# A change to a kernel

A Trainium2 kernel in raw Bass. Each change is traced through the code before it is run; then its result is given, and at the end why.

## The inputs

From the reference program:

~~~python
D_MODEL = 1024
BATCH = 1
SEQ = 512
DEPTH = 2
N_MIXERS = 4
D_FF = 2816
NORM_EPS = 1e-6
N_SUBLAYERS = 3
N_ADA = 3 * N_SUBLAYERS
POOL_WINDOWS = (2, 4, 8, 16)
POOL_GROUP = D_MODEL // len(POOL_WINDOWS)
POOL_MAX_W = max(POOL_WINDOWS)
FOX_HEADS = 16
FOX_HEAD_DIM = D_MODEL // FOX_HEADS
FOX_BLOCK = 128
S5_GROUP = 16
S5_GROUPS = D_MODEL // S5_GROUP
S5_STATE = 64
S5_DT_MIN = 1e-3
S5_DT_MAX = 1e-1
CONV_WIDTH = 3
LAYERS_PER_MIXER = tuple(len(range(m, DEPTH, N_MIXERS)) for m in range(N_MIXERS))
HEAD_DIM = 64
A_HEADS = 8
B_HEADS = 4
DILATED_CONFIGS = ((128, 1), (512, 4), (2048, 16))
MAX_WINDOW = 2048
Q_BLOCK = 128
A_WIDTH = A_HEADS * HEAD_DIM
B_QK_WIDTH = B_HEADS * 2 * HEAD_DIM
B_V_WIDTH = B_HEADS * 2 * HEAD_DIM
ATTN_IN = 3 * A_WIDTH + 2 * B_QK_WIDTH + B_V_WIDTH
ATTN_OUT = A_WIDTH + B_V_WIDTH
ATTN_SPLITS = (A_WIDTH, 2 * A_WIDTH, 3 * A_WIDTH, 3 * A_WIDTH + B_QK_WIDTH, 3 * A_WIDTH + 2 * B_QK_WIDTH)
LRU_WIDTH = D_MODEL
LRU_BLOCKS = 8
def setup_inputs(seed=0):
    out = dict(first_inputs(seed))
    for name, value in second_inputs(seed + 1).items():
        if name != "x":
            out[name + "_2"] = value
    return out
def setup_inputs(seed=0):
    import zlib
    import numpy as np
    out = dict(_drawn_inputs(seed))
    spreads = {}
    factors = {'norm_g': 3.893,
     'pool_scale': 3.228,
     'fox_q_gain': 8.0,
     'fox_k_gain': 8.0,
     'attn_norm_2': 3.626,
     'a_q_norm_2': 32.708,
     'a_k_norm_2': 40.372,
     'b_q_norm_2': 7.292,
     'b_k_norm_2': 7.352,
     'b_sub_norm_2': 157.857,
     'b_lam_q1_2': 32.448,
     'b_lam_k1_2': 200.0,
     'rec_norm_2': 20.439,
     'rec_conv_b_2': 13.783,
     'rec_gate_a_b_2': 58.646,
     'rec_gate_x_b_2': 57.278,
     'ffn_norm_2': 18.45,
     'ffn_conv_b_2': 31.924}
    for name, (base, spread) in spreads.items():
        noise = np.random.default_rng([zlib.crc32(name.encode()), seed]).standard_normal(out[name].shape)
        drawn = base * np.exp(spread * noise) if base else spread * noise
        out[name] = __import__('jax').numpy.asarray(drawn.astype(out[name].dtype))
    for name, factor in factors.items():
        out[name] = (out[name] * factor).astype(out[name].dtype)
    return out
~~~

## The kernel

This version passes the check below. Parts that the changes do not touch are left out, as marked.

~~~python
from contextlib import ExitStack
import numpy as np
import concourse.bass as bass
from concourse import mybir
F32, F32R, BF16, I32 = mybir.dt.float32, mybir.dt.float32r, mybir.dt.bfloat16, mybir.dt.int32
ALU = mybir.AluOpType
ACT = mybir.ActivationFunctionType
S, D, KT = 512, 1024, 8
DFF, FFN2 = 2816, 3072
NSUB = 6
ADA = 3 * D
EPS = 1e-6
RING = 4
HEADS, HD = 16, 64
MASKED = -1e30
RSQRT_SEED = float(0x5F3759DF)
SEG = [0, 128, 384, 768, 1280]
QORDER = (0, 2, 1, 3)
SUM_SLOT, LAST_SLOT = 3, 2
PIECE = 768
NPIECE = ADA // PIECE
LOG1P = [1 / 3, 1 / 5, 1 / 7, 1 / 9, 1 / 11, 1 / 13, 1 / 15]
_COLS = [("c", KT), ("adab", NSUB * 24), ("ng", NSUB * KT), ("pscale", KT), ("attn_norm", KT), ("rec_norm", KT),
# ... lines 24 to 26 left out
COL, NCOL = {}, 0
# ... lines 28 to 50 left out
    at = dict(c=0, g=0, n=0, x=0, e=0, cv=0, q=0, a=0, o=0)
    plan = []
    for kind, f in seq:
        st = dict(f, kind=kind, **at)
        plan.append(st)
        add = dict(c=0, g=0, n=0, x=0, e=0, cv=0, q=0, a=0, o=0)
# ... lines 57 to 82 left out
    for st, after in zip(plan, plan[1:] + [None]):
        st["next"] = after if after is not None and after["kind"] == "norm" else None
    return plan, at["c"]
def chunks_to(nt, t):
    return ((t + 1) * nt + 7) // 8
def build(nc, A, out, upto=None):
    plan, NCH = make_plan(upto)
    ctx = ExitStack()
    with ctx:
        def sb(name, shape, dt=F32, at=None):
            return (at or ctx).enter_context(nc.sbuf_tensor(name, shape, dt))
        def sem(name):
            return ctx.enter_context(nc.semaphore(name))
# ... lines 96 to 98 left out
        X = sb("X", [128, KT, S])
        HH = sb("HH", [128, KT, S], F32R)
        HL = sb("HL", [128, KT, S], F32R)
        with ExitStack() as hidden:
            AH = sb("AH", [128, 12, S], F32R, hidden)
            AL = sb("AL", [128, 12, S], F32R, hidden)
        arena = sb("arena", [128, 12 * 1024])
        acc = sb("acc", [128, 2, ADA])
        piece = sb("piece", [128, 2, PIECE])
        with ExitStack() as temps:
            WK = sb("WK", [128, 4, S], F32, temps)
            SG = sb("SG", [128, 2, S], F32, temps)
            PR = sb("PR", [128, 2, S], F32, temps)
            HT = sb("HT", [128, 2, S], F32, temps)
            PADS = sb("PADS", [128, 2, S + 16], F32, temps)
            sb("spare", [128, 224], F32, temps)
        SP_ = sb("SP_", [128, 2, 1280])
        PTS = sb("PTS", [128, 10, 128])
        TB = sb("TB", [128, 2, 1280])
# ... lines 118 to 124 left out
        mod = sb("mod", [128, NSUB, 24])
# ... lines 126 to 130 left out
        NM = sb("NM", [128, 2, 4])
        Z = sb("Z", [128, 4, 4])
        rz = sb("rz", [128, 2, 4])
        QB = arena[:, 0:4096].rearrange("p (k t) -> p k t", k=KT)
        KB = arena[:, 4096:8192].rearrange("p (k t) -> p k t", k=KT)
        VB = arena[:, 8192:12288].rearrange("p (k c) -> p k c", k=4)
        XIN = QB.rearrange("p k t -> p (k t)").rearrange("p (a c) -> p a c", a=4)
        ADA0 = arena[:, 4096:12288].rearrange("p (a c) -> p a c", a=4)
        OT = acc[:, 0, 0:1024].rearrange("p (s q w) -> p s q w", s=2, q=4)
        OTMP = acc[:, 0, 1024:1536].rearrange("p (q w) -> p q w", q=4)
        acc_tiles = acc[:, :, :].rearrange("p a c -> p (a c)").rearrange("p (k t) -> p k t", k=12)
        spare_tiles = piece[:, :, :].rearrange("p a c -> p (a c)").rearrange("p (k t) -> p k t", k=3)
        def lru_r(t):
            o = (4096 if t < 4 else 10240) + 512 * (t % 4)
            return arena[:, o:o + 512]
        def lru_i(t):
            return acc_tiles[:, t, :]
        def lru_t(t):
            return (SG if t % 4 < 2 else PR)[:, t % 2, :]
        def lru_a(t):
            return spare_tiles[:, t % 2, :]
        lru_x = spare_tiles[:, 2, :]
        def gelu_at(i):
            return acc_tiles[:, 8:12, :] if i == 0 else WK[:, :, :]
        PS = [ctx.enter_context(nc.psum_tensor(f"PS{i}", [128, 4, 512], F32)) for i in range(2)]
        def attend_bank(b, g):
            return PS[(g + b // 4) % 2][:, b % 4, :]
        negcum = nc.dram_tensor("negcum", (HEADS, S), F32, kind="Internal").ap()
        raw_full = [sem(f"raw_full{r}") for r in range(RING)]
        hi_done, lo_done, chunk_used, bank_free = sem("hi_done"), sem("lo_done"), sem("chunk_used"), sem("bank_free")
# ... lines 161 to 168 left out
        ht_done, hh_done, h_ready, vec_step, act_step = (sem("ht_done"), sem("hh_done"), sem("h_ready"),
                                                         sem("vec_step"), sem("act_step"))
# ... lines 171 to 178 left out
        pv_done, pv_read, sub_normed, o_turned, o_hi, o_ready = (sem("pv_done"), sem("pv_read"), sem("sub_normed"), sem("o_turned"), sem("o_hi"),
                                                    sem("o_ready"))
        lam_dot, lam_exp, sp_neg, sp_exp = sem("lam_dot"), sem("lam_exp"), sem("sp_neg"), sem("sp_exp")
        pad_done, pool_out = sem("pad_done"), sem("pool_out")
        rc_base, rc_tap, rc_hi, rc_ready, gelu_done = (sem("rc_base"), sem("rc_tap"), sem("rc_hi"), sem("rc_ready"),
                                                       sem("gelu_done"))
        rc_conv, gates_done, tanh_done, exp_done, t_read = (sem("rc_conv"), sem("gates_done"), sem("tanh_done"),
# ... lines 186 to 190 left out
        def P(name, i=0, n=1):
            c = COL[name] + i
            return par[:, c:c + n]
        def attn_scales(fox):
            return [0, 0, 1, 1] if fox else [2, 3, 4, 5]
        def qk_dst(fox, i):
            if fox:
                return (QB if i < 2 else KB)[:, 4 * (i % 2):4 * (i % 2) + 4, :]
            return (QB if i % 2 == 0 else KB)[:, 4 * (i // 2):4 * (i // 2) + 4, :]
# ... lines 200 to 207 left out
            def load(c, slot):
                sp.dma_start(raw[:, slot, :], A["stream"][c, :, :]).then_inc(raw_full[slot], 16)
# ... lines 210 to 231 left out
        def _(pl):
            pl.memset(ones[:, :], 1.0).then_inc(const_done, 1)
            pl.wait_ge(par_in, 64)
            pl.wait_ge(cond_done, 1)
            pl.wait_ge(ada0_step, 5)
            nsub = sum(1 for st in plan if st["kind"] == "norm" and st["s"] is not None)
            pieces = [(0, k, 2 * D + q * 512, 512) for k in range(KT) for q in range(2)]
            pieces += [(s, k, q * PIECE, PIECE) for s in range(1, nsub) for k in range(KT) for q in range(NPIECE)]
            def load_piece(m):
                if m >= 2:
                    pl.wait_ge(pool_step, 2 * (m - 1))
                s, k, c, n = pieces[m]
                layer, sub = s // 3, s % 3
                pl.dma_start(piece[:, m % 2, 0:n], A["ada_w"][layer, k * 128:(k + 1) * 128, sub * ADA + c:sub * ADA + c + n])\
                    .then_inc(piece_in[m % 2], 16)
            for m in range(2):
                load_piece(m)
            for m, (s, k, c, n) in enumerate(pieces):
                if k == 0 and c == 0 and s >= 2:
                    pl.wait_ge(ada_sum, 2 * (s - 1))
                w, a = piece[:, m % 2, 0:n], acc[:, s % 2, c:c + n]
                pl.wait_ge(piece_in[m % 2], 16 * (m // 2 + 1))
                pl.tensor_tensor(w, w, cond[:, k:k + 1].broadcast_to((128, n)), ALU.mult).then_inc(pool_step, 1)
                pl.wait_ge(pool_step, 2 * m + 1)
                if k == 0:
                    pl.tensor_copy(a, w).then_inc(pool_step, 1)
                else:
                    pl.tensor_tensor(a, a, w, ALU.add).then_inc(pool_step, 1)
                if k == KT - 1 and c + n == ADA:
                    pl.wait_ge(pool_step, 2 * m + 2)
                    pl.sem_inc(ada_ready, 1)
                if m + 2 < len(pieces):
                    load_piece(m + 2)
            for st in plan:
                if st["kind"] == "attend":
                    if st["fox"]:
                        pl.wait_ge(cum_done, 1)
                        pl.dma_start(negcum, HT[0:HEADS, 0, :]).then_inc(cum_out, 16)
                        pl.wait_ge(cum_out, 16)
                    for h in range(HEADS):
                        a = st["a"] + h
                        if h >= 2:
                            pl.wait_ge(s_ready, 4 * (a - 1))
                        elif h == 0:
                            pl.wait_ge(qk_done, 2 * (st["q"]))
                        if st["fox"]:
                            pl.dma_start(TB[:, a % 2, 0:S], negcum[h:h + 1, :].broadcast_to((128, S)))\
                                .then_inc(bias_in[a % 2], 16)
                        else:
                            hh = h if h < 8 else 8 + (h - 8) // 2
                            pl.dma_start(TB[:, a % 2, :], A["alibi"][hh, :, :]).then_inc(bias_in[a % 2], 16)
                if st["kind"] == "rec":
                    for t in range(KT):
                        pl.wait_ge(rc_ready, t + 1)
                        if t >= 1:
                            pl.wait_ge(ix_done, 2 * t)
                        pl.tensor_tensor(lru_x, AH[:, t, :].bitcast(F32), AL[:, t, :].bitcast(F32), ALU.add)\
                            .then_inc(ix_done, 1)
                        pl.wait_ge(gates_done, 2 * t + 2)
                        pl.wait_ge(ix_done, 2 * t + 1)
                        pl.tensor_tensor(lru_i(t), lru_i(t), lru_x, ALU.mult).then_inc(ix_done, 1)
        @block.scalar
        def _(act):
            at = dict(split=0)
            F = nc.scalar.activation
            def split(c, dc=0):
                r = c % RING
                act.wait_ge(raw_full[r], dc * 4 + 16 * (c // RING + 1))
                if c >= RING:
                    act.wait_ge(chunk_used, dc + (c + 1 - RING))
                F(wh[:, r, :], raw[:, r, :], ACT.Copy).then_inc(hi_done, 1)
            def split_until(n):
                while at["split"] < min(n, NCH):
                    split(at["split"])
                    at["split"] += 1
            def split_loop(n, dc):
                for c in range(at["split"], at["split"] + n):
                    split(c, dc)
            act.wait_ge(par_in, 64)
            F(cond[:, :], P("c", 0, KT), ACT.Silu).then_inc(cond_done, 1)
            F(identb[:, :], ident[:, :], ACT.Copy).then_inc(const_done, 1)
            F(maskb[:, :], maskf[:, :], ACT.Copy).then_inc(const_done, 1)
            act.wait_ge(sp_neg, 1)
            F(sp4[:, 1, :], sp4[:, 0, :], ACT.Exp).then_inc(sp_exp, 1)
            act.wait_ge(lam_dot, 1)
            F(lam[:, 2:4], lam[:, 0:2], ACT.Exp).then_inc(lam_exp, 1)
            def square(nm, k):
                n = nm["n"]
                if k % 4 < 3:
                    act.wait_ge(x_ready, nm["x"] - 6 + (k // 4) * 3 + k % 4 + 1)
                else:
                    act.wait_ge(bank_free, nm["g"] - 1 + k // 4)
                if 3 <= k <= 6:
                    act.wait_ge(sq_added, 6 * n + k - 2)
                slot = SUM_SLOT if k == 0 else LAST_SLOT if k == 7 else (k - 1) % 2
                F(WK[:, slot, :], X[:, k, :], ACT.Square).then_inc(sq_ready, 1)
            def tilewise_tail(st, c, nt):
                nm = st["next"]
                for t in range(4):
                    split_until(c + chunks_to(nt, t) + RING - 1)
                    if nm:
                        for k in (range(4) if t == 0 else ()):
                            square(nm, k)
                        square(nm, 4 + t)
                split_until(c + nt // 2 + RING)
            def head_exp(a, i):
                for m, qt in enumerate(QORDER):
                    act.wait_ge(s_ready, 4 * a + m + 1)
                    if m == 0 and i >= 4:
                        act.wait_ge(pv_read, a - 3)
                    seg = SP_[:, a % 2, SEG[qt]:SEG[qt + 1]]
                    F(seg, seg, ACT.Exp, bias=NM[:, a % 2, qt:qt + 1], scale=-1.0,
                      accum_out=Z[:, a % 4, qt:qt + 1]).then_inc(p_ready, 1)
            def hidden_group(st, e, g, c_end, cv, j, dt, it):
# ... lines 346 to 348 left out
                else:
                    for t in range(4):
# ... lines 351 to 353 left out
                        else:
                            w2 = par[:, bass.ds(it * 32 + (col + 2), 1)]
                            b = par[:, bass.ds(it * 32 + (col + 3), 1)]
                        F(WK[:, t, :], PS[g % 2][:, t, :], ACT.Identity, bias=b, scale=w2).then_inc(conv_base, 1)
                    act.wait_ge(bank_free, g + 1 + it * 2)
                    F(SG[:, :, :], WK[:, 0:2, :], ACT.Gelu_apprx_tanh).then_inc(gate_act, 1)
                if st["conv"] is None:
                    act.wait_ge(bank_free, g + 1 + it * 2)
                else:
                    act.wait_ge(prod, cv + 1 + it * 2)
                dst = AH[:, dt:dt + 2, :] if isinstance(dt, int) else AH[:, bass.ds(dt, 2), :]
                F(dst, PR[:, :, :], ACT.Copy).then_inc(act_hi, 1)
            for st in plan:
                kind, c, g = st["kind"], st["c"], st["g"]
                if kind == "norm":
                    n = st["n"]
                    act.wait_ge(mean_ready, n + 1)
                    F(st4[:, 1, :], st4[:, 0, :], ACT.Abs_reciprocal_sqrt).then_inc(seed_ready, 1)
                    split_until(c + RING)
                    for k in range(KT):
                        if k < 7:
                            act.wait_ge(ht_done, 7 * n + k + 1)
                        else:
                            act.wait_ge(bank_free, g + 1)
                        if st["pool"]:
                            if k >= 2:
                                act.wait_ge(pool_out, k - 1)
                            F(PADS[:, k % 2, 16:16 + S], HT[:, k % 2, :], ACT.Identity,
                              bias=mod[:, st["s"], k:k + 1]).then_inc(pad_done, 1)
                            act.wait_ge(pool_out, k + 1)
                            F(HH[:, k, :], PR[:, k % 2, :], ACT.Copy).then_inc(hh_done, 1)
                        elif st["s"] is not None:
                            F(HH[:, k, :], HT[:, k % 2, :], ACT.Identity,
                              bias=mod[:, st["s"], k:k + 1]).then_inc(hh_done, 1)
                        else:
                            F(HH[:, k, :], HT[:, k % 2, :], ACT.Copy).then_inc(hh_done, 1)
                elif kind == "ffn":
                    e, cv, j = st["e"], st["cv"], 0
                    c_last = c + sum(4 * ng + nt for ng, nt in st["halves"])
                    for ng, nt in st["halves"]:
# ... lines 394 to 420 left out
                elif kind == "attproj":
                    if st["fox"]:
                        split_until(c + 1 + RING)
                        act.wait_ge(f_neg, 1)
                        F(WK[0:HEADS, 1, :], WK[0:HEADS, 0, :], ACT.Exp).then_inc(f_exp, 1)
                        act.wait_ge(cum_done, 1)
                        c, g = c + 1, g + 1
                    for i in range(4):
# ... lines 429 to 433 left out
                        for t in range(4):
                            F(dst[:, t, :], PS[g % 2][:, t, :], ACT.Copy).then_inc(act_step, 1)
                            if t == 0 and i > 0:
                                act.wait_ge(qk_done, 2 * q)
                            F(WK[:, t, :], PS[g % 2][:, t, :], ACT.Square).then_inc(qk_square, 1)
                        for p in range(2):
                            if p == 0:
                                act.wait_ge(qk_var, q + 1)
                            else:
                                act.wait_ge(bank_free, g + 1)
                            F(PR[:, :, :], SG[:, :, :], ACT.Abs_reciprocal_sqrt).then_inc(qk_root, 1)
                            split_until(c_end + RING + 2 + p)
                            if p == 0 or i == 3:
# ... lines 447 to 472 left out
                    def rec_base(t):
                        col = COL["recconv"] + t * 5
                        F(WK[:, t % 4, :], PS[(g0 + t // 4) % 2][:, t % 4, :], ACT.Identity, bias=par[:, col + 4:col + 5],
                          scale=par[:, col + 3:col + 4]).then_inc(rc_base, 1)
                    def rec_hi(t):
                        act.wait_ge(rc_conv, t + 1)
                        F(AH[:, t, :], WK[:, t % 4, :], ACT.Copy).then_inc(rc_hi, 1)
# ... lines 480 to 540 left out
        def _(dve):
            at = dict(split=0, step=0)
            TT, TS, STT = nc.vector.tensor_tensor, nc.vector.tensor_scalar, nc.vector.scalar_tensor_tensor
            def link(ins):
                at["step"] += 1
                ins.then_inc(vec_step, 1)
                dve.wait_ge(vec_step, at["step"])
            def split(c, dc=0):
                r = c % RING
                dve.wait_ge(hi_done, dc + (c + 1))
                TT(wl[:, r, :], raw[:, r, :], wh[:, r, :].bitcast(F32), ALU.subtract).then_inc(lo_done, 1)
            def split_until(n):
                while at["split"] < min(n, NCH):
                    split(at["split"])
                    at["split"] += 1
            def rsqrt(y, v, t, last=None):
                link(TS(y.bitcast(I32), v.bitcast(I32), -0.5, RSQRT_SEED, ALU.mult, ALU.add))
                for i in range(3):
                    link(TT(t, v, y, ALU.mult))
                    link(STT(t, t, -0.5, y, ALU.mult, ALU.mult))
                    ins = STT(y, t, 1.5, y, ALU.add, ALU.mult)
                    if i == 2 and last is not None:
                        ins.then_inc(last, 1)
                    else:
                        link(ins)
            def log1p_half(w, e, z, p):
                link(TS(z, e, 2.0, None, ALU.add))
                link(nc.vector.reciprocal(z, z))
                link(TT(w, e, z, ALU.mult))
                link(TT(z, w, w, ALU.mult))
                link(TS(p, z, LOG1P[-1], None, ALU.mult))
                for cc in LOG1P[-2::-1]:
                    link(STT(p, p, cc, z, ALU.add, ALU.mult))
                link(STT(w, p, 1.0, w, ALU.add, ALU.mult))
# ... lines 575 to 592 left out
            dve.wait_ge(lam_exp, 1)
            link(TT(lam[:, 4:5], lam[:, 3:4], lam[:, 2:3], ALU.subtract))
            link(TS(lam[:, 5:6], lam[:, 4:5], -0.2, None, ALU.add))
            link(nc.vector.memset(PADS[:, :, 0:16], 0.0))
            def add_out(st, g, c_end, first, gate):
                dve.wait_ge(chunk_used, c_end)
                for t in range(4):
                    k = first + t
                    x, p = X[:, k, :], PS[g % 2][:, t, :]
                    if gate is None:
                        ins = TT(x, p, x, ALU.add)
                    else:
                        ins = STT(x, p, gate[:, k:k + 1], x, ALU.mult, ALU.add)
                    ins.then_inc(x_ready if t < 3 else bank_free, 1)
            def ada0(k):
                dve.wait_ge(ada0_in[k % 4], 16 * (k // 4 + 1))
                if k == 0:
                    TS(acc[:, 0, 0:2 * D], ADA0[:, 0, :], cond[:, 0:1], None, ALU.mult).then_inc(ada0_step, 1)
                else:
                    dve.wait_ge(ada0_step, k)
                    STT(acc[:, 0, 0:2 * D], ADA0[:, k % 4, :], cond[:, k:k + 1], acc[:, 0, 0:2 * D],
                        ALU.mult, ALU.add).then_inc(ada0_step, 1)
            def add_square(nm, k):
                dve.wait_ge(sq_ready, 8 * nm["n"] + k + 1)
                if k > 1:
                    dve.wait_ge(sq_added, 6 * nm["n"] + k - 1)
                TT(WK[:, SUM_SLOT, :], WK[:, SUM_SLOT, :], WK[:, (k - 1) % 2, :], ALU.add).then_inc(sq_added, 1)
            def modulation(nm, i, g=None):
                s, ps = nm["s"], PS[(nm["g"] if g is None else g) % 2]
                dve.wait_ge(ada_sum, 2 * s + 1 + i)
                if i == 0:
                    link(TT(mod[:, s, 0:16], ps[:, 1, 0:16], P("adab", 24 * s, 16), ALU.add))
                    link(STT(mod[:, s, 8:16], mod[:, s, 8:16], 1.0, P("ng", KT * s, KT), ALU.add, ALU.mult))
                else:
                    gate = mod[:, s, 16:24]
                    half = 1.0 if s % 3 == 1 else 0.5
                    link(TT(gate, ps[:, 1, 16:24], P("adab", 24 * s + 16, 8), ALU.add))
                    link(TS(gate, gate, half, half, ALU.mult, ALU.add))
                    if s == 1:
                        link(TT(gate, gate, P("pscale", 0, KT), ALU.mult))
                if g is not None:
                    dve.sem_inc(gate_read, 1)
# ... lines 635 to 656 left out
            def head_scores(a, i, fox, g):
                dve.wait_ge(bias_in[a % 2], 16 * (a // 2 + 1))
                if i >= 2:
                    dve.wait_ge(tr_done, 3 * (a - 1))
                for bk, qts in ((0, (0, 2)), (1, (1,)), (2, (3,))):
                    dve.wait_ge(score_done, 3 * a + bk + 1)
                    for qt in qts:
                        w, o = 128 * (qt + 1), (128 if qt == 2 else 0)
                        bias = TB[:, a % 2, 0:w] if fox else TB[:, a % 2, SEG[qt]:SEG[qt + 1]]
                        nc.vector.tensor_tensor_reduce(
                            SP_[:, a % 2, SEG[qt]:SEG[qt + 1]], attend_bank(bk, g)[:, o:o + w], bias, -1.0, 3e38,
                            ALU.add, ALU.min, NM[:, a % 2, qt:qt + 1]).then_inc(s_ready, 1)
            def hidden_group(st, e, g, cv, j, dt, it):
                dve.wait_ge(a_ready, e + 1 + it * 2)
                if st["conv"] is None:
                    dve.wait_ge(gate_act, e + 1 + it * 2)
                    TT(PR[:, :, :], SG[:, :, :], PS[g % 2][:, 2:4, :], ALU.mult).then_inc(bank_free, 1)
                else:
                    for tap in (1, 0):
# ... lines 676 to 686 left out
                    dve.wait_ge(gate_act, e + 1 + it * 2)
                    TT(PR[:, :, :], SG[:, :, :], WK[:, 2:4, :], ALU.mult).then_inc(prod, 1)
                dve.wait_ge(act_hi, e + 1 + it * 2)
                dst, hi = ((AL[:, dt:dt + 2, :], AH[:, dt:dt + 2, :]) if isinstance(dt, int) else
                           (AL[:, bass.ds(dt, 2), :], AH[:, bass.ds(dt, 2), :]))
                TT(dst, PR[:, :, :], hi.bitcast(F32), ALU.subtract).then_inc(a_ready, 1)
            for st in plan:
                kind, c, g = st["kind"], st["c"], st["g"]
# ... lines 695 to 702 left out
                elif kind == "norm":
                    n, s, ps = st["n"], st["s"], PS[g % 2]
                    dve.wait_ge(sq_used, n + 1)
                    TS(st4[:, 0, :], ps[:, 0, 0:4], 1.0 / D, EPS, ALU.mult, ALU.add).then_inc(mean_ready, 1)
                    y, t_ = st4[:, 1, :], st4[:, 2, :]
                    dve.wait_ge(seed_ready, n + 1)
                    link(TT(t_, st4[:, 0, :], y, ALU.mult))
                    link(STT(t_, t_, -0.5, y, ALU.mult, ALU.mult))
                    STT(y, t_, 1.5, y, ALU.add, ALU.mult).then_inc(root_ready, 1)
                    if s == 0:
                        for k in range(5, KT):
                            ada0(k)
                        split_until(2)
                        modulation(st, 0)
                    if s != 0:
                        split_until(st["c"] + RING)
                    dve.wait_ge(rb_ready, n + 1)
                    def finish_tile(k):
                        if st["pool"]:
                            dve.wait_ge(pad_done, k + 1)
                            pad, w = PADS[:, k % 2, :], 2 << (k // 2)
                            bufs = [WK[:, :, :].rearrange("p a b -> p (a b)")[:, i * 528:(i + 1) * 528] for i in range(2)]
                            src, lo, sh, i = pad, 0, 1, 0
                            while sh < w:
                                dst = bufs[i % 2]
                                lo += sh
                                link(TT(dst[:, lo:528], src[:, lo:528], src[:, lo - sh:528 - sh], ALU.add))
                                src, sh, i = dst, sh * 2, i + 1
                            o = PR[:, k % 2, :]
                            if k >= 2:
                                dve.wait_ge(hh_done, 8 * n + k - 1)
                            link(STT(o, src[:, 16:528], 1.0 / w, pad[:, 16:528], ALU.mult, ALU.subtract))
                            link(TT(o[:, 0:w], src[:, 16:16 + w], P("invc", 16 * (k // 2), w), ALU.mult))
                            TT(o[:, 0:w], o[:, 0:w], pad[:, 16:16 + w], ALU.subtract).then_inc(pool_out, 1)
                            dve.wait_ge(hh_done, 8 * n + k + 1)
                            TT(HL[:, k, :], o, HH[:, k, :].bitcast(F32), ALU.subtract).then_inc(h_ready, 1)
                        else:
                            dve.wait_ge(hh_done, 8 * n + k + 1)
                            hh = HH[:, k, :].bitcast(F32)
                            if s is not None:
                                STT(HL[:, k, :], HT[:, k % 2, :], mod[:, s, k:k + 1], hh, ALU.add, ALU.subtract)\
                                    .then_inc(h_ready, 1)
                            else:
                                TT(HL[:, k, :], HT[:, k % 2, :], hh, ALU.subtract).then_inc(h_ready, 1)
                    for k in range(KT):
                        gain = mod[:, s, 8 + k:9 + k] if s is not None else P(st["gain"], st["gcol"] + k)
                        if k >= 2:
                            dve.wait_ge(h_ready, 8 * n + k - 1)
                        STT(HT[:, k % 2, :], X[:, k, :], gain, ps[:, 2, :], ALU.mult, ALU.mult)\
                            .then_inc(ht_done if k < 7 else bank_free, 1)
                        if k >= 1:
                            finish_tile(k - 1)
                        if k == 2 and s:
                            modulation(st, 1)
                        if s == 0 and k in (2, 4):
                            split_until(2 + k // 2)
                    finish_tile(KT - 1)
                elif kind == "ffn":
                    e, cv, j = st["e"], st["cv"], 0
                    gate = None if st["gate"] is None else mod[:, st["gate"], 16:24]
# ... lines 763 to 844 left out
                elif kind == "attend":
                    a0, fox = st["a"], st["fox"]
                    for i in range(HEADS + 4):
# ... lines 848 to 862 left out
                        if 0 <= h < HEADS:
                            W = 128 if wide else 64
# ... lines 865 to 900 left out
                    def y_lo(tiles):
                        for t in tiles:
                            dve.wait_ge(y_hi, t + 1)
                            TT(HL[:, t, :], gelu_at(t // 4)[:, t % 4, :], HH[:, t, :].bitcast(F32), ALU.subtract)\
                                .then_inc(o_ready, 1)
                    def rec_tap(t, tap):
                        sh, col = 3 - tap, COL["recconv"] + t * 5 + tap
                        if tap == 2:
                            dve.wait_ge(rc_base, t + 1)
                        else:
                            dve.wait_ge(rc_tap, (4 * (1 - tap) + t + 1) if t < 4 else 2 * t + 1 + (1 - tap))
                        y = WK[:, t % 4, sh:S]
                        STT(y, PS[(g0 + t // 4) % 2][:, t % 4, 0:S - sh], par[:, col:col + 1], y, ALU.mult, ALU.add)\
                            .then_inc(rc_tap if tap else rc_conv, 1)
                    def rec_lo(t):
                        dve.wait_ge(rc_hi, t + 1)
                        TT(AL[:, t, :], WK[:, t % 4, :], AH[:, t, :].bitcast(F32), ALU.subtract).then_inc(rc_ready, 1)
# ... lines 918 to 972 left out
        def _(pe):
            MM = nc.tensor.matmul
            def unit(c, half, g, operands, first, last, dc=0, swap=False, lo_after=None):
# ... lines 976 to 978 left out
                def weights(part, j):
                    return part[:, r, 512 * half + 128 * j:512 * half + 128 * j + 128]
# ... lines 981 to 997 left out
                if half == 1:
                    mm.then_inc(chunk_used, 1)
            def group(c, g, n, tiles, ready=None, inserts=None, dc=0, dg=0, swap=False):
                if g >= 2:
                    pe.wait_ge(bank_free, dg + (g - 1))
                for k in range(n):
                    lo_after = None
                    for s_, v in (ready(k) if ready else ()):
                        if k == 0 and s_ is h_ready and not swap:
                            lo_after = (s_, v)
                            pe.wait_ge(hh_done, v)
                        else:
                            pe.wait_ge(s_, v)
                    unit(c + k // 2, k % 2, g, lambda j: tiles(k, j), k == 0, k == n - 1, dc, swap, lo_after)
                    if inserts and k in inserts:
                        inserts[k]()
            def ada_sums(nm, i0, i1, g=None):
                s = nm["s"]
                if s == 0 and i0 == 0:
                    pe.wait_ge(ada0_step, KT)
                else:
                    pe.wait_ge(ada_ready, s + 1)
                for i in range(i0, i1):
                    mm = MM(PS[(nm["g"] if g is None else g) % 2][:, 1, i:i + 1], acc[:, s % 2, 128 * i:128 * i + 128], ones[:, 0:1],
                            start=True, stop=True)
                if i1 in (16, 24):
                    mm.then_inc(ada_sum, 1)
            def square_sums(nm, slot):
                if slot == SUM_SLOT:
                    pe.wait_ge(sq_added, 6 * nm["n"] + 6)
                else:
                    pe.wait_ge(sq_ready, 8 * nm["n"] + 8)
                for a in range(4):
                    mm = MM(PS[nm["g"] % 2][:, 0, a:a + 1], WK[:, slot, 128 * a:128 * a + 128], ones[:, 0:1],
                            start=(slot == SUM_SLOT and a == 0), stop=(slot == LAST_SLOT), skip_group_check=True)
                if slot == LAST_SLOT:
                    mm.then_inc(sq_used, 1)
            def tilewise(st, c, g, nt, operand):
                nm = st["next"]
                pe.wait_ge(bank_free, g - 1)
                for b in range(4 * nt):
                    j, k, r = b // nt, b % nt, (c + b // 8) % RING
                    if b % 8 == 0:
                        pe.wait_ge(lo_done, c + b // 8 + 1)
                    if nm and b == (2 * nt if nt > 2 else 4 * nt - 1):
                        pe.wait_ge(bank_free, nm["g"] - 1)
                        if nm["s"] is not None:
                            ada_sums(nm, 0, 16)
                    if nm and nt > 2 and b == 4 * nt - 2:
                        square_sums(nm, SUM_SLOT)
                    xh, xl = operand(j, k)
                    w = slice(128 * (b % 8), 128 * (b % 8) + 128)
                    for i, (l, x) in enumerate(((wh[:, r, w], xh), (wh[:, r, w], xl), (wl[:, r, w], xh))):
                        mm = MM(PS[g % 2][:, j, :], l, x, start=(k == 0 and i == 0), stop=(k == nt - 1 and i == 2))
                    if b % 8 == 7:
                        mm.then_inc(chunk_used, 1)
                if nm and nt == 2:
                    square_sums(nm, SUM_SLOT)
# ... lines 1056 to 1068 left out
            def h_tile(k, j):
                return HH[:, k, :], HL[:, k, :]
            def a_tile(k, j):
                return AH[:, k, :], AL[:, k, :]
            pe.wait_ge(par_in, 64)
            pe.wait_ge(const_done, 3)
            for st in plan:
# ... lines 1076 to 1125 left out
                elif kind == "poolmix":
                    group(c, g, 2, lambda k, j: (HH[:, 2 * (j // 2) + k, :], HL[:, 2 * (j // 2) + k, :]),
                          lambda k: [(h_ready, 8 * n - 8 + 3 + k)])
                    pe.wait_ge(h_ready, 8 * n)
                    tilewise(st, c + 1, g + 1, 2,
                             lambda j, k: (HH[:, 4 + 2 * (j // 2) + k, :], HL[:, 4 + 2 * (j // 2) + k, :]))
                elif kind == "attproj":
                    q, pend = st["q"], []
                    def stat(gq, t, idx):
                        def go():
                            pe.wait_ge(qk_square, idx + 1)
                            MM(PS[gq % 2][:, t, :], bones[:, :], WK[:, t, :], start=True, stop=True).then_inc(qk_stat, 1)
                        return go
                    if st["fox"]:
                        pe.wait_ge(bank_free, g - 1)
                        for k in range(KT):
                            pe.wait_ge(h_ready, 8 * n - 8 + k + 1)
                            if k == 0:
                                pe.wait_ge(lo_done, c + 1)
# ... lines 1145 to 1159 left out
                                def first_scores(fox=st["fox"], g=g, q=st["q"]):
                                    pe.wait_ge(bank_free, g)
                                    pe.wait_ge(qk_done, 2 * q + 8)
                                    head_mms(0, fox, g + 1)
# ... lines 1164 to 1168 left out
                elif kind == "attend":
# ... lines 1170 to 1172 left out
                    for i in range(HEADS + 3):
# ... lines 1174 to 1177 left out
                        if 2 <= i <= HEADS + 1:
                            b, h = a - 2, i - 2
                            wide = not fox and h >= 8
                            W = 128 if wide else 64
# ... lines 1182 to 1218 left out
                        def ready(k):
                            if k == KT - 1:
                                return [(bank_free, ga + 1)]
                            return [(o_ready, st["o"] - (KT - 1) + k + 1)]
                    else:
                        def ready(k):
                            return [(o_ready, st["o"] - KT + k + 1)]
# ... lines 1226 to 1248 left out
def _pack(inp):
    f = {k: np.asarray(v) for k, v in inp.items()}
    units = []
    def rows(w, k):
        return w[128 * k:128 * k + 128]
    def dense(w, cols):
        for c in cols:
            for k in range(w.shape[0] // 128):
                units.append(rows(w, k)[:, c:c + 512])
    def tilewise(w, c):
        nk = w.shape[0] // 128
        blocks = [rows(w, k)[:, c + 128 * j:c + 128 * j + 128] for j in range(4) for k in range(nk)]
        for i in range(0, len(blocks), 4):
            units.append(np.concatenate(blocks[i:i + 4], 1))
    def project(w):
        dense(w, (0,))
        tilewise(w, 512)
    def ffn(w_in, w_out, halves):
        width, g0, k0 = w_in.shape[1] // 2, 0, 0
        for ng, nt in halves:
# ... lines 1269 to 1312 left out
    def put(name, a):
        a = np.asarray(a)
        par[:a.shape[0], COL[name]:COL[name] + a.shape[1]] = a
    def cols(v):
        return np.asarray(v).reshape(-1, 128).T
# ... lines 1318 to 1324 left out
    for n_, k_ in (("fq", "fox_q_gain"), ("fk", "fox_k_gain"), ("aq", "a_q_norm_2"), ("ak", "a_k_norm_2"),
                   ("bq", "b_q_norm_2"), ("bk", "b_k_norm_2")):
        put(n_, cols(np.tile(f[k_][0], 2)))
# ... lines 1328 to 1350 left out
    count = (causal & (dist <= 128)) * 1 + (causal & (dist % 4 == 0)) + (causal & (dist % 16 == 0))
# ... lines 1352 to 1359 left out
def kernel(**inputs):
# ... lines 1361 to 1367 left out
    A = {n: nc.dram_tensor("in_" + n, a.shape, mybir.dt.from_np(a.dtype), kind="ExternalInput").ap() for n, a in arrays.items()}
    out = nc.dram_tensor("out", (1, S, D), F32, kind="ExternalOutput").ap()
# ... lines 1370 to 1373 left out
~~~

## The check

Each version is built for the chip and then run in the instruction-level simulator with its race detector on. The run must end, and the outputs must be finite and agree with the reference within bounds. A version can fail by a data race, a semaphore race, a deadlock, NaN or inf, wrong values, a read of memory that it has not written, or a refusal by the build. The simulator fills memory that was never written with NaN and refuses most reads of bytes that still belong to an earlier tile.

## Change 1, to the kernel above

~~~diff
--- before.py
+++ after.py
@@ -17,6 +17,7 @@
 SEG = [0, 128, 384, 768, 1280]
 QORDER = (0, 2, 1, 3)
 SUM_SLOT, LAST_SLOT = 3, 2
+POOL_ORDER = (4, 5, 6, 7, 0, 1, 2, 3)
 PIECE = 768
 NPIECE = ADA // PIECE
 LOG1P = [1 / 3, 1 / 5, 1 / 7, 1 / 9, 1 / 11, 1 / 13, 1 / 15]
@@ -110,8 +111,7 @@
             SG = sb("SG", [128, 2, S], F32, temps)
             PR = sb("PR", [128, 2, S], F32, temps)
             HT = sb("HT", [128, 2, S], F32, temps)
-            PADS = sb("PADS", [128, 2, S + 16], F32, temps)
-            sb("spare", [128, 224], F32, temps)
+            sb("spare", [128, 1280], F32, temps)
         SP_ = sb("SP_", [128, 2, 1280])
         PTS = sb("PTS", [128, 10, 128])
         TB = sb("TB", [128, 2, 1280])
@@ -138,6 +138,17 @@
         ADA0 = arena[:, 4096:12288].rearrange("p (a c) -> p a c", a=4)
         OT = acc[:, 0, 0:1024].rearrange("p (s q w) -> p s q w", s=2, q=4)
         OTMP = acc[:, 0, 1024:1536].rearrange("p (q w) -> p q w", q=4)
+        LPAD = S + 16
+        PADS = arena[:, 0:8 * LPAD].rearrange("p (k t) -> p k t", k=KT)
+        SUMS = [arena[:, (8 + 2 * i) * LPAD:(10 + 2 * i) * LPAD].rearrange("p (k t) -> p k t", k=2) for i in range(5)]
+        def window_sums(engine_add, pair, bufs):
+            src, lo, sh, i = PADS[:, 2 * pair:2 * pair + 2, :], 0, 1, 0
+            while sh < 2 << pair:
+                dst = SUMS[bufs[i % len(bufs)]]
+                lo += sh
+                engine_add(dst[:, :, lo:LPAD], src[:, :, lo:LPAD], src[:, :, lo - sh:LPAD - sh])
+                src, sh, i = dst, sh * 2, i + 1
+            return src
         acc_tiles = acc[:, :, :].rearrange("p a c -> p (a c)").rearrange("p (k t) -> p k t", k=12)
         spare_tiles = piece[:, :, :].rearrange("p a c -> p (a c)").rearrange("p (k t) -> p k t", k=3)
         def lru_r(t):
@@ -179,7 +190,7 @@
         pv_done, pv_read, sub_normed, o_turned, o_hi, o_ready = (sem("pv_done"), sem("pv_read"), sem("sub_normed"), sem("o_turned"), sem("o_hi"),
                                                     sem("o_ready"))
         lam_dot, lam_exp, sp_neg, sp_exp = sem("lam_dot"), sem("lam_exp"), sem("sp_neg"), sem("sp_exp")
-        pad_done, pool_out = sem("pad_done"), sem("pool_out")
+        pad_done, pool_out, tree_step, tree_done = sem("pad_done"), sem("pool_out"), sem("tree_step"), sem("tree_done")
         rc_base, rc_tap, rc_hi, rc_ready, gelu_done = (sem("rc_base"), sem("rc_tap"), sem("rc_hi"), sem("rc_ready"),
                                                        sem("gelu_done"))
         rc_conv, gates_done, tanh_done, exp_done, t_read = (sem("rc_conv"), sem("gates_done"), sem("tanh_done"),
@@ -234,6 +245,7 @@
             pl.wait_ge(par_in, 64)
             pl.wait_ge(cond_done, 1)
             pl.wait_ge(ada0_step, 5)
+            at = dict(tree=0)
             nsub = sum(1 for st in plan if st["kind"] == "norm" and st["s"] is not None)
             pieces = [(0, k, 2 * D + q * 512, 512) for k in range(KT) for q in range(2)]
             pieces += [(s, k, q * PIECE, PIECE) for s in range(1, nsub) for k in range(KT) for q in range(NPIECE)]
@@ -262,6 +274,15 @@
                     pl.sem_inc(ada_ready, 1)
                 if m + 2 < len(pieces):
                     load_piece(m + 2)
+                if s == 1 and k == KT - 1 and c + n == ADA:
+                    def add(dst, a, b):
+                        pl.tensor_tensor(dst, a, b, ALU.add).then_inc(tree_step, 1)
+                        at["tree"] += 1
+                        pl.wait_ge(tree_step, at["tree"])
+                    for i, (pair, bufs) in enumerate(((2, (2, 4)), (3, (4, 3)))):
+                        pl.wait_ge(pad_done, 2 * i + 2)
+                        window_sums(add, pair, bufs)
+                        pl.sem_inc(tree_done, 1)
             for st in plan:
                 if st["kind"] == "attend":
                     if st["fox"]:
@@ -370,23 +391,24 @@
                     act.wait_ge(mean_ready, n + 1)
                     F(st4[:, 1, :], st4[:, 0, :], ACT.Abs_reciprocal_sqrt).then_inc(seed_ready, 1)
                     split_until(c + RING)
-                    for k in range(KT):
-                        if k < 7:
-                            act.wait_ge(ht_done, 7 * n + k + 1)
+                    for i in range(KT):
+                        k = POOL_ORDER[i] if st["pool"] else i
+                        if i < 7:
+                            act.wait_ge(ht_done, 7 * n + i + 1)
                         else:
                             act.wait_ge(bank_free, g + 1)
                         if st["pool"]:
-                            if k >= 2:
-                                act.wait_ge(pool_out, k - 1)
-                            F(PADS[:, k % 2, 16:16 + S], HT[:, k % 2, :], ACT.Identity,
-                              bias=mod[:, st["s"], k:k + 1]).then_inc(pad_done, 1)
-                            act.wait_ge(pool_out, k + 1)
-                            F(HH[:, k, :], PR[:, k % 2, :], ACT.Copy).then_inc(hh_done, 1)
+                            pad = PADS[:, k, 16:LPAD]
+                            F(pad, pad, ACT.Identity, bias=mod[:, st["s"], k:k + 1]).then_inc(pad_done, 1)
                         elif st["s"] is not None:
                             F(HH[:, k, :], HT[:, k % 2, :], ACT.Identity,
                               bias=mod[:, st["s"], k:k + 1]).then_inc(hh_done, 1)
                         else:
                             F(HH[:, k, :], HT[:, k % 2, :], ACT.Copy).then_inc(hh_done, 1)
+                    for pair in range(4) if st["pool"] else ():
+                        act.wait_ge(pool_out, pair + 1)
+                        F(HH[:, 2 * pair:2 * pair + 2, :], PADS[:, 2 * pair:2 * pair + 2, 16:LPAD], ACT.Copy)\
+                            .then_inc(hh_done, 2)
                 elif kind == "ffn":
                     e, cv, j = st["e"], st["cv"], 0
                     c_last = c + sum(4 * ng + nt for ng, nt in st["halves"])
@@ -593,7 +615,6 @@
             dve.wait_ge(lam_exp, 1)
             link(TT(lam[:, 4:5], lam[:, 3:4], lam[:, 2:3], ALU.subtract))
             link(TS(lam[:, 5:6], lam[:, 4:5], -0.2, None, ALU.add))
-            link(nc.vector.memset(PADS[:, :, 0:16], 0.0))
             def add_out(st, g, c_end, first, gate):
                 dve.wait_ge(chunk_used, c_end)
                 for t in range(4):
@@ -716,35 +737,48 @@
                         modulation(st, 0)
                     if s != 0:
                         split_until(st["c"] + RING)
+                    if st["pool"]:
+                        link(nc.vector.memset(PADS[:, :, 0:16], 0.0))
                     dve.wait_ge(rb_ready, n + 1)
                     def finish_tile(k):
-                        if st["pool"]:
-                            dve.wait_ge(pad_done, k + 1)
-                            pad, w = PADS[:, k % 2, :], 2 << (k // 2)
-                            bufs = [WK[:, :, :].rearrange("p a b -> p (a b)")[:, i * 528:(i + 1) * 528] for i in range(2)]
-                            src, lo, sh, i = pad, 0, 1, 0
-                            while sh < w:
-                                dst = bufs[i % 2]
-                                lo += sh
-                                link(TT(dst[:, lo:528], src[:, lo:528], src[:, lo - sh:528 - sh], ALU.add))
-                                src, sh, i = dst, sh * 2, i + 1
-                            o = PR[:, k % 2, :]
-                            if k >= 2:
-                                dve.wait_ge(hh_done, 8 * n + k - 1)
-                            link(STT(o, src[:, 16:528], 1.0 / w, pad[:, 16:528], ALU.mult, ALU.subtract))
-                            link(TT(o[:, 0:w], src[:, 16:16 + w], P("invc", 16 * (k // 2), w), ALU.mult))
-                            TT(o[:, 0:w], o[:, 0:w], pad[:, 16:16 + w], ALU.subtract).then_inc(pool_out, 1)
-                            dve.wait_ge(hh_done, 8 * n + k + 1)
-                            TT(HL[:, k, :], o, HH[:, k, :].bitcast(F32), ALU.subtract).then_inc(h_ready, 1)
+                        dve.wait_ge(hh_done, 8 * n + k + 1)
+                        hh = HH[:, k, :].bitcast(F32)
+                        if s is not None:
+                            STT(HL[:, k, :], HT[:, k % 2, :], mod[:, s, k:k + 1], hh, ALU.add, ALU.subtract)\
+                                .then_inc(h_ready, 1)
                         else:
-                            dve.wait_ge(hh_done, 8 * n + k + 1)
-                            hh = HH[:, k, :].bitcast(F32)
-                            if s is not None:
-                                STT(HL[:, k, :], HT[:, k % 2, :], mod[:, s, k:k + 1], hh, ALU.add, ALU.subtract)\
-                                    .then_inc(h_ready, 1)
+                            TT(HL[:, k, :], HT[:, k % 2, :], hh, ALU.subtract).then_inc(h_ready, 1)
+                    def pool_lo(pair):
+                        dve.wait_ge(hh_done, 8 * n + 2 * pair + 2)
+                        tiles = slice(2 * pair, 2 * pair + 2)
+                        TT(HL[:, tiles, :], PADS[:, tiles, 16:LPAD], HH[:, tiles, :].bitcast(F32), ALU.subtract)\
+                            .then_inc(h_ready, 2)
+                    if st["pool"]:
+                        for i, k in enumerate(POOL_ORDER):
+                            if i == 4:
+                                modulation(st, 1)
+                            STT(PADS[:, k, 16:LPAD], X[:, k, :], mod[:, s, 8 + k:9 + k], ps[:, 2, :], ALU.mult, ALU.mult)\
+                                .then_inc(ht_done if i < 7 else bank_free, 1)
+                        for pair in range(4):
+                            w = 2 << pair
+                            if pair < 2:
+                                dve.wait_ge(pad_done, 6 + 2 * pair)
+                                sums = window_sums(lambda dst, a, b: link(TT(dst, a, b, ALU.add)), pair,
+                                                   ((0,), (1, 0))[pair])
                             else:
-                                TT(HL[:, k, :], HT[:, k % 2, :], hh, ALU.subtract).then_inc(h_ready, 1)
-                    for k in range(KT):
+                                dve.wait_ge(tree_done, pair - 1)
+                                sums = SUMS[pair]
+                            pads = PADS[:, 2 * pair:2 * pair + 2, :]
+                            count = P("invc", 16 * pair, w).unsqueeze(1).broadcast_to((128, 2, w))
+                            head, first, rest = sums[:, :, 16:16 + w], pads[:, :, 16:16 + w], slice(16 + w, LPAD)
+                            link(TT(head, head, count, ALU.mult))
+                            link(TT(first, head, first, ALU.subtract))
+                            STT(pads[:, :, rest], sums[:, :, rest], 1.0 / w, pads[:, :, rest], ALU.mult, ALU.subtract)\
+                                .then_inc(pool_out, 1)
+                            if pair:
+                                pool_lo(pair - 1)
+                        pool_lo(3)
+                    for k in range(KT) if not st["pool"] else ():
                         gain = mod[:, s, 8 + k:9 + k] if s is not None else P(st["gain"], st["gcol"] + k)
                         if k >= 2:
                             dve.wait_ge(h_ready, 8 * n + k - 1)
@@ -756,7 +790,8 @@
                             modulation(st, 1)
                         if s == 0 and k in (2, 4):
                             split_until(2 + k // 2)
-                    finish_tile(KT - 1)
+                    if not st["pool"]:
+                        finish_tile(KT - 1)
                 elif kind == "ffn":
                     e, cv, j = st["e"], st["cv"], 0
                     gate = None if st["gate"] is None else mod[:, st["gate"], 16:24]
@@ -1032,7 +1067,7 @@
                             start=(slot == SUM_SLOT and a == 0), stop=(slot == LAST_SLOT), skip_group_check=True)
                 if slot == LAST_SLOT:
                     mm.then_inc(sq_used, 1)
-            def tilewise(st, c, g, nt, operand):
+            def tilewise(st, c, g, nt, operand, ready=None):
                 nm = st["next"]
                 pe.wait_ge(bank_free, g - 1)
                 for b in range(4 * nt):
@@ -1045,6 +1080,8 @@
                             ada_sums(nm, 0, 16)
                     if nm and nt > 2 and b == 4 * nt - 2:
                         square_sums(nm, SUM_SLOT)
+                    if ready and k == 0:
+                        pe.wait_ge(*ready(j))
                     xh, xl = operand(j, k)
                     w = slice(128 * (b % 8), 128 * (b % 8) + 128)
                     for i, (l, x) in enumerate(((wh[:, r, w], xh), (wh[:, r, w], xl), (wl[:, r, w], xh))):
@@ -1126,9 +1163,9 @@
                 elif kind == "poolmix":
                     group(c, g, 2, lambda k, j: (HH[:, 2 * (j // 2) + k, :], HL[:, 2 * (j // 2) + k, :]),
                           lambda k: [(h_ready, 8 * n - 8 + 3 + k)])
-                    pe.wait_ge(h_ready, 8 * n)
                     tilewise(st, c + 1, g + 1, 2,
-                             lambda j, k: (HH[:, 4 + 2 * (j // 2) + k, :], HL[:, 4 + 2 * (j // 2) + k, :]))
+                             lambda j, k: (HH[:, 4 + 2 * (j // 2) + k, :], HL[:, 4 + 2 * (j // 2) + k, :]),
+                             lambda j: (h_ready, 8 * n - 2 + 2 * (j // 2)))
                 elif kind == "attproj":
                     q, pend = st["q"], []
                     def stat(gq, t, idx):
~~~

### Trace

1. Hunks in diff order.
 - `POOL_ORDER = (4,5,6,7,0,1,2,3)` is added.
 - The temps lose `PADS` (2*528 = 1056 words), and `spare` goes from 224 to 1280 words.
 - `PADS` becomes `arena[:, 0:4224]`, and `SUMS[0..4]` take 1056 words each from 4224 to 9504. `window_sums` is added.
 - Semaphores `tree_step` and `tree_done` are added.
 - Pool engine: after the last s=1 piece it sums pairs 2 and 3.
 - ScalarE: pads are biased in place, then four pair copies go to `HH`, each `then_inc(hh_done, 2)`.
 - VectorE: the early memset is removed and one is added in the pool norm. The pool body is rewritten with `pool_lo` and `h_ready` +2.
 - TensorE: `tilewise` takes `ready`, and poolmix waits per j.

2. Space. 1056 + 224 = 1280, so the temps keep their size. The last sums buffer ends at 18*528 = 9504, below 12288. In bounds.

3. Who else owns arena bytes? `AH` and `AL` are allocated in `hidden`, released, and `arena` follows with 2*12*512 = 12288 words, so `PADS` lies over `AH`. Could the new memset hit hidden tiles that TensorE still reads? It follows `dve.wait_ge(sq_used, n + 1)`. That increment is on the `LAST_SLOT` matmul, which waits for all eight squares. The square of X tile 7 waits `bank_free` from `tilewise_tail`, which follows `chunk_used` of the final chunk. The Trainium skill states that matmuls complete in program order. Every ffn read of `AH`/`AL` is finished.

4. `ADA0` covers 4096:12288 and `XIN` 0:4096. `ada0(k)` waits each `ada0_in`, and k=5..7 run in norm s=0. The s=0 modulation waits `ada_sum`, whose matmul waits `ada0_step` = 8. `XIN` feeds X, which must exist before norm 0. Both users are finished by norm 1.

5. Afterwards, the next ffn writes `AH`/`AL`. Its inputs come from a norm over X that includes poolmix's result, which needs `h_ready` up to 8n. The last arena readers are `pool_lo(3)` and the ScalarE copy of pair 3, and both precede that value. Pool-engine reads precede `tree_done` = 2, which VectorE awaited. Ordered.

6. Pad production. VectorE writes `PADS[:, k, 16:528]` for i=0..7. i=0..6 increment `ht_done`, and i=7 increments `bank_free`. ScalarE waits `7*n+i+1` for i<7 and `bank_free` g+1 for i=7, the same totals as before. `pad_done` 2 means tiles 4,5; 4 means 6,7; 6 means 0,1; 8 means 2,3. The Pool engine waits 2 and 4 for pairs 2 and 3; VectorE waits `6 + 2*pair` = 6, 8 for pairs 0 and 1. All match.

7. The left padding: every sum reads columns 0..15. The memset covers `PADS[:, :, 0:16]` under `link`, before the first STT, so it reaches the Pool engine through `ht_done` and `pad_done`. Nobody else writes those columns before the reads.

8. `window_sums` by hand.
 - Pair 0: sh=1, dst SUMS[0], lo=1, one trip.
 - Pair 1, bufs (1,0): SUMS[1] lo=1, then SUMS[0] lo=3; returns SUMS[0].
 - Pair 2, bufs (2,4): 2, 4, 2 with lo=1, 3, 7; ends in SUMS[2].
 - Pair 3, bufs (4,3): 4, 3, 4, 3 with lo=1, 3, 7, 15; ends in SUMS[3].
 VectorE reads `SUMS[pair]`, which is 2 and 3: right. Each source starts at lo-sh, at or above its predecessor's lo (3-2=1, 7-4=3, 15-8=7). No unwritten word is read, and column 16 is always present.

9. Does pair 1 overwrite SUMS[0] while pair 0's last STT reads it? That STT carries only `pool_out`. Between them stands the linked TT into SUMS[1], whose `vec_step` wait holds the next write. VectorE is a strict FIFO, and a completed later instruction covers the earlier one, as `add_out` also relies on when one `bank_free` stands for four PSUM reads. Closed by that link.

10. Pool engine chaining. Each add increments `tree_step` and waits for it (7 in all), which meets the skill's warning that the Q7 cores are not ordered by program order. `pl.sem_inc(tree_done, 1)` follows the last wait. Pair 3 reuses SUMS[4] after pair 2 has fully completed. The operands are SBUF only.

11. Deadlock? The tree sits after `pl.sem_inc(ada_ready, 1)` for s=1 (value 2) and waits for norm 1, which needs `ada_ready` 2 only. `ada_sums` for s=2 in poolmix needs 3, supplied after the tree. The tree needs `pad_done` 4, reached before any poolmix work. `modulation(st, 1)` at i=4 waits `ada_sum` 4; the TensorE norm lines are left out, but the earlier form waited for it after two finished tiles, and at i=4 four scaled tiles exist. One dependency dropped is on `h_ready`, which the printed poolmix lines take only after the norm. The PSUM read of gates ends before i=7 frees the bank.

12. Arithmetic. head becomes sum*invc under link, first = head - pad under link, and rest = sum/w - pad. The old code wrote the same values. `invc` index 16*pair equals 16*(k//2). The count operand is 128 x 2 x w with a zero middle step, legal for reading. The in-place slices match element for element.

13. `pool_out` pair+1 gates the ScalarE copy; both pad writes precede it, the first being linked. `pool_lo(p)` waits `hh_done` 8n+2p+2; ScalarE adds 2 per pair, total 8. VectorE posts `pool_out` before it waits for that pair, so no cycle. The Pool engine no longer reads pair 2 or 3 when VectorE rewrites them, by `tree_done` 1 and 2.

14. Is +2 from a compute instruction acceptable? The skill's rule says compute semaphores go by 1, with DMA by 16. `then_inc(sem, n)` takes an amount, and each semaphore has one incrementing engine. The builder's behaviour is not shown, so a small risk stays.

15. TensorE. With base B = 8n-8, group k=0 waits `hh_done` and `h_ready` at B+3, now met at B+4: tiles 0..3, enough for tiles 0 and 2. k=1 waits B+4. Tilewise j=0,1 waits B+6 for tiles 4,5; j=2,3 waits B+8 for 6,7. Its bank is the norm's, guarded by `bank_free` g-1, which includes the i=7 STT. Closed.

16. Removed waits: the pool path drops the `h_ready` wait that guarded `HT`, which it no longer uses. `WK` and `PR` also drop out as scratch. Squares of the next norm write `WK` after ScalarE saw `mean_ready`, which follows the earlier `sq_used`.

17. No fault is established. The riskiest access is the new `PADS`/`SUMS` storage over `AH`/`AL`, closed by `dve.wait_ge(sq_used, n + 1)` before the memset. Residual risk lies in the +2 increments and the `unsqueeze` operand. The forecast is a pass.

Verdict before the run: it passes the check (chance of passing: 84 in 100).

### Result

The version passed the check.

## Why change 1 passed

A near version failed with a data race:

~~~text
RaceCondition: Single-core race (core 0)
WRITE(arena) without proper synchronization with prior op READ(arena) which is DVE instruction #205, but this WRITE is only synchronized with DVE instructions through #204.
[cut]
~~~

From that version to this one:

~~~diff
--- before.py
+++ after.py
@@ -765,5 +765,5 @@
                                 dve.wait_ge(pad_done, 6 + 2 * pair)
                                 sums = window_sums(lambda dst, a, b: link(TT(dst, a, b, ALU.add)), pair,
-                                                   ((0,), (0, 1))[pair])
+                                                   ((0,), (1, 0))[pair])
                             else:
                                 dve.wait_ge(tree_done, pair - 1)
~~~

The tightest place is the reuse of `SUMS[0]` on VectorE. Pair 0 sums into `SUMS[0]`, and its last instruction, the STT over `sums[:, :, rest]`, reads that buffer and carries only `.then_inc(pool_out, 1)`. VectorE never waits on `pool_out`, and the `pad_done` wait for 8 does not depend on that read.

With `((0,), (1, 0))[pair]`, pair 1 first writes `SUMS[1]` through `link`. The `vec_step` wait on that later TT also covers the earlier STT, since the Trainium skill calls VectorE's queue strict FIFO. Only then does the second TT write `SUMS[0]`.

The near version has `(0, 1)`, so pair 1's first TT writes `SUMS[0]` straight after the STT. The message reports a WRITE(arena) against READ(arena) in DVE #205, synchronized only through #204. Likely #205 is the unlinked STT and #204 the linked `link(TT(first, head, first, ALU.subtract))`; the message does not name the writing line. The values would be consistent there, with the result in `SUMS[1]`, so only ordering differs.

The deciding rule is in the message: a VectorE write after a VectorE read of the same bytes needs a synchronized completion. Whether the near version would do harm on a chip is not run.

The trace in hindsight. The forecast was right. Step 9 decided it: it names the STT that "carries only `pool_out`" and the linked TT into `SUMS[1]` standing before the next write to `SUMS[0]`. Step 8's buffer order agrees with the code: pair 1 goes 1 then 0, pair 2 ends in `SUMS[2]`, pair 3 in `SUMS[3]`. Step 10's seven adds are 3 + 4.



Step 17 names the overlay on `AH`/`AL` as riskiest, while the near run broke at step 9's place. The result settles, for builder and simulator, the doubts of step 14 on the +2 increments and step 17 on the `unsqueeze` operand. Steps 11 and 15 lean partly on left-out norm and plan lines.

To carry over. When VectorE scratch buffers rotate across iterations, find the last unlinked reader of each buffer and check that a wait on it or on a later VectorE instruction, or an explicit drain, stands before that buffer's next write; the order of buffer indices alone can decide it.
